# A change to a kernel

A Trainium2 kernel in Tile for eight cores. Each change is traced through the code before it is run; then its result is given, and at the end why.

## The inputs

From the reference program:

~~~python
D_MODEL = 1024
BATCH = 1
SEQ = 512
DEPTH = 1
D_MIX = D_MODEL
D_CONV = 512
N_CONV_GROUPS = 8
CONV_WIDTH = 3
N_HEADS = 8
HEAD_DIM = 64
D_ATTN = N_HEADS * HEAD_DIM
D_IN = 3 * D_CONV + 3 * D_ATTN
MOBA_BLOCK = 256
MOBA_TOPK = 3
Q_CHUNK = 64
N_GROUPS = 4
EXPERTS_PER_GROUP = 8
N_EXPERTS = N_GROUPS * EXPERTS_PER_GROUP
TOP_K_INNER = 2
D_EXPERT = 512
DISPATCH_BLOCK = 256
PLE_DIM = 256
LN_EPS = 1e-5
DEEPNORM_ALPHA = (2 * DEPTH) ** 0.25
DEEPNORM_BETA = (8 * DEPTH) ** -0.25
kernel_name = "hymba_conv_moba_hmoe_deepnorm"
_drawn_inputs = setup_float32
def setup_float32(seed: int = 0) -> dict:
    key = jax.random.key(0)
    ks = jax.random.split(key, 20)
    f32 = jnp.float32
    nrm = lambda k, shape, sc: jax.random.normal(k, shape, f32) * sc
    L = DEPTH
    return {
        "x": nrm(ks[0], (BATCH, SEQ, D_MODEL), 1.0),
        "p": nrm(ks[1], (DEPTH, BATCH, SEQ, PLE_DIM), 1.0),
        "w_in": nrm(ks[2], (L, D_MODEL, D_IN), D_MODEL ** -0.5),
        "w_conv": nrm(ks[3], (L, CONV_WIDTH, D_CONV), CONV_WIDTH ** -0.5),
        "w_out": nrm(ks[4], (L, D_MIX, D_MODEL), D_MIX ** -0.5 * DEEPNORM_BETA),
        "ln1_g": 1.0 + nrm(ks[5], (L, D_MODEL), 0.02),
        "ln1_b": nrm(ks[6], (L, D_MODEL), 0.02),
        "w_router_g": nrm(ks[7], (L, D_MODEL, N_GROUPS), D_MODEL ** -0.5),
        "b_router_g": nrm(ks[8], (L, N_GROUPS), 0.01),
        "w_router_e": nrm(ks[9], (L, D_MODEL, N_EXPERTS), D_MODEL ** -0.5),
        "b_router_e": nrm(ks[10], (L, N_EXPERTS), 0.01),
        "w_gate": nrm(ks[11], (L, N_EXPERTS, D_MODEL, D_EXPERT), D_MODEL ** -0.5),
        "w_up": nrm(ks[12], (L, N_EXPERTS, D_MODEL, D_EXPERT), D_MODEL ** -0.5),
        "w_down": nrm(ks[13], (L, N_EXPERTS, D_EXPERT, D_MODEL), D_EXPERT ** -0.5 * DEEPNORM_BETA),
        "w_ple_gate": nrm(ks[14], (L, D_MODEL, D_MODEL), D_MODEL ** -0.5),
        "w_ple_proj": nrm(ks[15], (L, PLE_DIM, D_MODEL), PLE_DIM ** -0.5 * DEEPNORM_BETA),
        "ln2_g": 1.0 + nrm(ks[16], (L, D_MODEL), 0.02),
        "ln2_b": nrm(ks[17], (L, D_MODEL), 0.02),
    }
def setup_float32(seed=0):
    import zlib
    import numpy as np
    out = dict(_drawn_inputs(seed))
    spreads = {}
    factors = {'b_router_g': 21.743, 'b_router_e': 8.0, 'ln2_g': 8.181, 'ln2_b': 8.22}
    for name, (base, spread) in spreads.items():
        noise = np.random.default_rng([zlib.crc32(name.encode()), seed]).standard_normal(out[name].shape)
        drawn = base * np.exp(spread * noise) if base else spread * noise
        out[name] = __import__('jax').numpy.asarray(drawn.astype(out[name].dtype))
    for name, factor in factors.items():
        out[name] = (out[name] * factor).astype(out[name].dtype)
    return out
def setup_inputs():
    return {k: jnp.asarray(v).astype(jnp.bfloat16) for k, v in setup_float32(0).items()}
~~~

## The kernel

This version passes the check below. Parts that the changes do not touch are left out, as marked.

~~~python
import math
import concourse.bass as bass
from concourse import mybir
from concourse.kernels.custom_comms.operand import DstId, get_peer_info, remote_transfer
from concourse.libnrt import ArmIdentity
BF = mybir.dt.bfloat16
F32 = mybir.dt.float32
I32 = mybir.dt.int32
U32 = mybir.dt.uint32
ALU = mybir.AluOpType
ACT = mybir.ActivationFunctionType
AX = mybir.AxisListType
G = [list(range(8))]
ALPHA = 2.0 ** 0.25
EPS = 1e-5
CAP = 64
DEPTH = 6
BATCH_A = 15
BATCH_B = 6
BATCH_C = 1
WARM_RS1 = 0
WARM_ROUTER = 3
WARM_WALL = 6
NEG = -1.0e30
CORES = ("core_a", "core_b", "hbm")
def input_shard_spec():
    return {
        "w_gate": (None, CORES, None, None),
        "w_up": (None, CORES, None, None),
        "w_down": (None, CORES, None, None),
        "w_ple_gate": (None, None, CORES),
        "w_ple_proj": (None, None, CORES),
    }
def kernel(tc, ins, outs):
# ... lines 35 to 40 left out
    def order(later, earlier, sync=False):
        later = getattr(later, "ins", later)
        earlier = getattr(earlier, "ins", earlier)
        cls = mybir.DependencyClass.Sync if sync else mybir.DependencyClass.NoSync
        tc.add_manual_dep(later, earlier.name, mybir.DependencyInfo(cls, mybir.DependencyReason.DATA), reason="order")
    with tc.sbuf_pool(name="big", bufs=1) as big, tc.sbuf_pool(name="wk", bufs=2) as wk:
        nc.scalar.preload_act_table_set("natural_log_exp_and_others")
        ones = big.tile([128, 128], BF, name="ones")
        nc.gpsimd.memset(ones[:], 1.0)
        ident = big.tile([128, 128], BF, name="ident")
# ... lines 51 to 53 left out
        zer = big.tile([128, 512], BF, name="zer")
        nc.vector.memset(zer[:], 0.0)
        cmask = big.tile([128, 128], BF, name="cmask")
# ... lines 57 to 59 left out
        triu = big.tile([128, 128], BF, name="triu")
# ... lines 61 to 63 left out
        iotas = big.tile([128, 64], BF, name="iotas")
        nc.gpsimd.iota(iotas[:], pattern=[[1, 64]], base=1, channel_multiplier=0, allow_small_or_imprecise_dtypes=True)
        hsel = big.tile([2, 128], BF, name="hsel")
# ... lines 67 to 75 left out
        iou = big.tile([64, 32], U32, name="iou")
        nc.gpsimd.iota(iou[:], pattern=[[1, 32]], base=0, channel_multiplier=0)
        pair = big.tile([128, 128], F32, name="pair")
# ... lines 79 to 83 left out
        sgn = big.tile([128, 1], F32, name="sgn")
        nc.vector.memset(sgn[0:64], 1.0)
        nc.vector.memset(sgn[64:128], -1.0)
        sel = big.tile([128, 4, 64], BF, name="sel")
        nc.vector.memset(sel[:], 0.0)
        selr = big.tile([128, 16], F32, name="selr")
# ... lines 90 to 94 left out
        epst = big.tile([128, 1], F32, name="epst")
        nc.vector.memset(epst[:], EPS)
        lnat = big.tile([128, 1], F32, name="lnat")
        nc.vector.memset(lnat[:], math.log(ALPHA))
        def P(i):
            return tc.keep_in_program_order(i)
        def mm(*a, **k):
            return P(nc.tensor.matmul(*a, **k))
        def tr(*a, **k):
            return P(nc.tensor.transpose(*a, **k))
        part2 = big.tile([128, 4, 1024], BF, name="part2")
        xs = []
        for t in range(4):
            xt_ = big.tile([128, 1024], BF, name=f"x{t}", tag=f"x{t}")
            P(nc.sync.dma_start(out=xt_[:], in_=x[t * 128 : (t + 1) * 128, :]))
            xs.append(xt_)
        wi = big.tile([128, 8, 6, 64], BF, name="wi", tag="wi")
# ... lines 112 to 114 left out
        wo = big.tile([128, 1024], BF, name="wo", tag="wo")
# ... lines 116 to 118 left out
        wcv = big.tile([128, 3], BF, name="wcv")
# ... lines 120 to 123 left out
        wcf = big.tile([128, 3], F32, name="wcf")
        nc.gpsimd.tensor_copy(out=wcf[0:64, :], in_=wcv[0:64, :])
        cdg = big.tile([128, 3, 64], BF, name="cdg")
# ... lines 127 to 134 left out
        gbr = big.tile([2, 4, 512], BF, name="gbr")
        for i, n in enumerate(("ln1_g", "ln1_b", "ln2_g", "ln2_b")):
            nc.gpsimd.dma_start(out=gbr[:, i, :], in_=ins[n][0].rearrange("(h d) -> h d", h=2))
        wre = big.tile([128, 2, 4, 32], BF, name="wre")
        wrg = big.tile([128, 2, 4, 4], BF, name="wrg")
        with nc.allow_non_contiguous_dma(reason="tiny"):
            nc.gpsimd.dma_start(out=wre[:], in_=ins["w_router_e"][0].rearrange("(h p j) e -> p h j e", h=2, j=4))
            nc.gpsimd.dma_start(out=wrg[:], in_=ins["w_router_g"][0].rearrange("(h p j) e -> p h j e", h=2, j=4))
        wr = big.tile([128, 8, 40], BF, name="wr")
# ... lines 144 to 146 left out
        rb = big.tile([1, 40], BF, name="rb")
# ... lines 148 to 150 left out
        wga = big.tile([128, 4, 8, 512], BF, name="wga")
        wua = big.tile([128, 4, 8, 512], BF, name="wua")
        wda = big.tile([128, 4, 4, 1024], BF, name="wda")
        wg, wu, wd = ([w[:, e] for e in range(4)] for w in (wga, wua, wda))
        p_sb = big.tile([128, 4, 256], BF, name="p_sb")
        wpp = big.tile([128, 2, 128], BF, name="wpp")
        wpg = big.tile([128, 8, 128], BF, name="wpg")
        queue = []
        def pieces(tile_, src, n):
            k = tile_.shape[1]
            for i in range(n):
                sl = slice(i * k // n, (i + 1) * k // n)
                queue.append((tile_[:, sl, :], src[:, sl, :]))
        queue.append((wpp[:], ins["w_ple_proj"][0].rearrange("(p k) c -> p k c", k=2)))
        queue.append(
            (
                wpg[:].rearrange("p (h j) c -> p h j c", h=2),
                ins["w_ple_gate"][0].rearrange("(h p j) c -> p h j c", h=2, j=4),
            )
        )
        queue.append((p_sb[:], ins["p"][0, 0].rearrange("(t q) d -> q t d", q=128)))
        for e in range(4):
            pieces(wg[e], ins["w_gate"][0, e].rearrange("(k p) f -> p k f", p=128), 4)
            pieces(wu[e], ins["w_up"][0, e].rearrange("(k p) f -> p k f", p=128), 4)
        for cs, n in ((slice(0, 512), 2), (slice(512, 768), 1), (slice(768, 1024), 1)):
            for e in range(4):
                src = ins["w_down"][0, e].rearrange("(k p) d -> p k d", p=128)
                pieces(wd[e][:, :, cs], src[:, :, cs], n)
        issued = []
        def weights(n, gate=None):
            for i in range(n):
                if not queue:
                    return
                dst, src = queue.pop(0)
                d = P(nc.sync.dma_start(out=dst, in_=src))
                if len(issued) >= DEPTH:
                    order(d, issued[-DEPTH], sync=True)
                if gate is not None and i == 0:
                    order(d, gate, sync=True)
                issued.append(d)
        weights(BATCH_A)
        pv_id = nc.vector.partition_id()
        pg_id = nc.gpsimd.partition_id()
        selx = big.tile([128, 4, 64], BF, name="selx")
# ... lines 195 to 197 left out
        xT = big.tile([128, 8, 512], BF, name="xT")
        qT = big.tile([64, 512], BF, name="qT")
        kT = big.tile([64, 512], BF, name="kT")
        v_sb = big.tile([128, 4, 64], BF, name="v_sb")
        mixT = big.tile([128, 512], BF, name="mixT")
        gb = {n: big.tile([128, 512], BF, name=n) for n in ("ln1_g", "ln1_b", "ln2_g", "ln2_b")}
        with tc.psum_pool(name="ps1", bufs=2) as ps:
            def warm1(n):
                wt = ps.tile([128, 512], F32, name="wt1", tag="po", bufs=1)
                for i in range(n):
                    mm(wt[:], lhsT=zer[:, 0:128], rhs=zer[:], start=(i == 0), stop=(i == n - 1))
            warm1(5)
            for t in range(4):
                pta = ps.tile([128, 5, 128], BF, name="xta", tag="tp")
                ptb = ps.tile([128, 3, 128], BF, name="xtb", tag="mm")
# ... lines 213 to 217 left out
            def project(outs_, k0, k1):
                for k in range(k0, k1):
                    for half, (ap, s) in enumerate(outs_):
                        mm(
                            ap[half * 64 : half * 64 + 64, :],
                            lhsT=wi[:, k, s, :],
                            rhs=xT[:, k, :],
                            start=(k == 0),
                            stop=(k == 7),
                        )
            pq = ps.tile([128, 512], F32, name="pq", tag="tp")
            pk = ps.tile([128, 512], F32, name="pk", tag="tp")
# ... lines 230 to 232 left out
            scA = ps.tile([128, 512], F32, name="scA", tag="scA", bufs=1)
            scB = ps.tile([128, 512], F32, name="scB", tag="scB", bufs=1)
            scC = ps.tile([128, 256], F32, name="scC", tag="scC", bufs=1)
            sc = [scB[:, 384:512], scC[:, :], scB[:, 0:384], scA[:, :]]
            pr, ri = [None] * 4, [None] * 4
            def scores(t):
                n = (t + 1) * 128
                mm(sc[t], lhsT=qT[:, t * 128 : n], rhs=kT[:, 0:n], start=True, stop=False)
                mm(sc[t][:, t * 128 : n], lhsT=ident[:], rhs=cmask[:], start=False, stop=True)
            nms = [wk.tile([128, 1], F32, name=f"nm{t}") for t in range(4)]
            def row_max(t):
                P(nc.vector.tensor_reduce(out=nms[t][:], in_=sc[t], axis=AX.X, op=ALU.max, negate=True))
            def softmax(t):
                pr[t] = big.tile([128, (t + 1) * 128], BF, name=f"pr{t}")
                rs = wk.tile([128, 1], F32, name=f"rs{t}")
                P(
                    nc.scalar.activation(
                        out=pr[t][:], in_=sc[t], func=ACT.Exp, bias=nms[t][:], scale=1.0, accum_out=rs[:]
                    )
                )
                r = wk.tile([128, 1], F32, name=f"ri{t}")
                P(nc.vector.reciprocal(out=r[:], in_=rs[:]))
                ri[t] = big.tile([128, 128], BF, name=f"dg{t}")
                P(nc.vector.tensor_scalar(out=ri[t][:], in0=ident[:], scalar1=r[:], scalar2=None, op0=ALU.mult))
            pTs_ = [None] * 4
            def probs_t(t, tag):
                ptp = ps.tile([128, 4, 128], F32, name="ptp", tag=tag, bufs=1 if tag == "scB" else 2)
                for kb in range(t + 1):
                    mm(ptp[:, kb, :], lhsT=pr[t][:, kb * 128 : (kb + 1) * 128], rhs=ri[t][:], start=True, stop=True)
                pT = big.tile([128, 4, 128], BF, name=f"pT{t}")
                if t < 1:
                    P(nc.vector.tensor_copy(out=pT[:, 0 : t + 1, :], in_=ptp[:, 0 : t + 1, :]))
                else:
                    P(nc.scalar.copy(out=pT[:, 0 : t + 1, :], in_=ptp[:, 0 : t + 1, :]))
                pTs_[t] = pT
            def values(t):
                n = (t + 1) * 128
                for kb in range(t + 1):
                    mm(
                        po[0:64, t * 128 : n],
                        lhsT=v_sb[:, kb, :],
                        rhs=pTs_[t][:, kb, :],
                        start=(kb == 0),
                        stop=(kb == t),
                    )
            pvT = ps.tile([128, 512], F32, name="pvT", tag="mm")
            pcb = ps.tile([128, 512], F32, name="pcb", tag="mm")
# ... lines 280 to 287 left out
            vT = big.tile([64, 512], BF, name="vT")
            P(nc.scalar.copy(out=vT[:], in_=pvT[0:64, :]))
            cbs = big.tile([128, 512], F32, name="cbs", tag="fc")
            P(nc.scalar.copy(out=cbs[64:128, :], in_=pcb[64:128, :]))
            pch = ps.tile([128, 512], F32, name="pch", tag="po", bufs=1)
            pcc = ps.tile([128, 512], F32, name="pcc", tag="tp")
# ... lines 294 to 296 left out
            ccs = big.tile([64, 512], F32, name="ccs", tag="fb")
            u = big.tile([64, 514], BF, name="u")
# ... lines 299 to 307 left out
            pvt = ps.tile([128, 4, 64], BF, name="pvt", tag="scA", bufs=1)
# ... lines 309 to 314 left out
            yc = [ps.tile([128, 256], F32, name=f"yc{g}", tag=("scC", "tp")[g], bufs=(1, 2)[g]) for g in range(2)]
            for g in range(2):
# ... lines 317 to 325 left out
                P(
                    nc.vector.tensor_tensor(
                        out=mixT[64:128, cs], in0=yc[g][64:128, :], in1=cbs[64:128, cs], op=ALU.mult
                    )
                )
            po = ps.tile([128, 512], F32, name="po", tag="po", bufs=1)
            for t in (3, 2, 0, 1):
                values(t)
            for g in range(2):
                cs = slice(g * 256, (g + 1) * 256)
                P(nc.scalar.copy(out=mixT[0:64, cs], in_=po[0:64, cs]))
        ps_cm = tc.psum_pool(name="ps2", bufs=2, reuse_waits="tile")
        ps = ps_cm.__enter__()
        def warm(n, cols=512):
            if n == 0:
                return
            wt = ps.tile([128, 512], F32, name="wt", tag="b")
            for i in range(n):
                mm(wt[:, 0:cols], lhsT=zer[:, 0:128], rhs=zer[:, 0:cols], start=(i == 0), stop=(i == n - 1))
        part1 = big.tile([128, 4, 1024], BF, name="part1")
        rs1 = big.tile([128, 4, 1024], BF, name="rs1")
        for h in range(2):
            for t in range(4):
                if t < 2:
                    pm = ps.tile([128, 512], F32, name="pm", tag="b")
                else:
                    pm = ps.tile([128, 512], F32, name="pm", tag="c", bufs=3)
                mm(pm[:], lhsT=mixT[:, t * 128 : (t + 1) * 128], rhs=wo[:, h * 512 : (h + 1) * 512], start=True, stop=True)
                dst = part1[:, t, h * 512 : (h + 1) * 512]
                if t % 2 == 0:
                    last_pm = nc.vector.tensor_scalar(out=dst, in0=pm[:], scalar1=1.0 / ALPHA, scalar2=None, op0=ALU.mult)
                else:
                    last_pm = nc.scalar.mul(out=dst, in_=pm[:], mul=1.0 / ALPHA)
        PIECES = ((0, 0, 512), (1, 0, 256), (1, 256, 256))
        mark = big.tile([1, 8], F32, name="mark")
        marks = iter(range(8))
        def marker():
            i = next(marks)
            return P(nc.gpsimd.memset(mark[:, i : i + 1], 0.0))
        def send_partial(c, src, dst, i):
            h, c0, n = PIECES[i]
            return c.remote_dma_broadcast_einops(
                dst[:, :, h * 512 + c0 : h * 512 + c0 + n],
                src[:, :, h * 512 + c0 : h * 512 + c0 + n],
                remote_sem=c.sems[i],
                rearrange="R (S p) t c -> S (R p) t c",
                sizes={"t": 4, "p": 16},
            )
        def wait_partials(c, dst, i, tot):
            h, c0, n = PIECES[i]
            c.wait_inc(c.sems[i], tot, acquire=[dst[:, :, h * 512 + c0 : h * 512 + c0 + n]])
        def sum_partials(dst, i, acc, last):
            h, c0, n = PIECES[i]
            rows = slice(h * 64, (h + 1) * 64)
            for c1 in range(c0, c0 + n, 256):
                for t in range(4):
                    mm(
                        acc[c1 // 256][rows, :],
                        lhsT=sel[:, t, :],
                        rhs=dst[:, t, h * 512 + c1 : h * 512 + c1 + 256],
                        start=False,
                        stop=(last and t == 3),
                    )
        def layer_norm(z, g, b, dst, wa, wb):
            st = wk.tile([128, 2, 6], F32, name="st")
            for c in range(2):
                nc.vector.bn_stats(out=st[:, c, :], in_=z[c][:])
            mv = wk.tile([128, 3], F32, name="mv")
            nc.vector.bn_aggr(out=mv[:, 0:2], in_=st[:])
            nc.vector.tensor_tensor(out=mv[:, 2:3], in0=mv[:, 0:1], in1=sgn[:], op=ALU.mult)
            pp = ps.tile([128, 3], F32, name="pp", tag="sm", bufs=1)
            warm(wa)
            mm(pp[:], lhsT=pair[:], rhs=mv[:], start=True, stop=True)
            warm(wb)
            ms = wk.tile([128, 3], F32, name="ms")
            nc.vector.tensor_copy(out=ms[:], in_=pp[:])
            var = wk.tile([128, 1], F32, name="var")
            nc.vector.scalar_tensor_tensor(
                out=var[:], in0=ms[:, 2:3], scalar=ms[:, 2:3], in1=ms[:, 1:2], op0=ALU.mult, op1=ALU.add
            )
            lv = wk.tile([128, 1], F32, name="lv")
            nc.scalar.activation(out=lv[:], in_=var[:], func=ACT.Ln, bias=epst[:], scale=ALPHA * ALPHA)
            rstd = wk.tile([128, 1], F32, name="rstd")
            nc.scalar.activation(out=rstd[:], in_=lv[:], func=ACT.Exp, scale=-0.5, bias=lnat[:])
            a = big.tile([128, 512], F32, name="za", tag="fa")
            for c in range(2):
                cs = slice(c * 256, (c + 1) * 256)
                nc.vector.scalar_tensor_tensor(
                    out=a[:, cs], in0=z[c][:], scalar=ms[:, 0:1], in1=g[:, cs], op0=ALU.subtract, op1=ALU.mult
                )
            for dc, cs in dst:
                nc.vector.scalar_tensor_tensor(
                    out=dc, in0=a[:, cs], scalar=rstd[:], in1=b[:, cs], op0=ALU.mult, op1=ALU.add
                )
            return a, rstd
        def broadcast_gb(i, n):
            pgb = ps.tile([128, 512], F32, name="pgb", tag="b")
            mm(pgb[:], lhsT=hsel[:], rhs=gbr[:, i, :], start=True, stop=True)
            if i == 0:
                nc.vector.tensor_copy(out=gb[n][:], in_=pgb[:])
            else:
                P(nc.scalar.copy(out=gb[n][:], in_=pgb[:]))
        acc1 = [ps.tile([128, 256], F32, name="acc", tag=f"acc{c}", bufs=1) for c in range(2)]
        def base(acc, rhs, rows=slice(0, 128), start=False):
            for c in range(2):
                mm(
                    acc[c][rows, :],
                    lhsT=ident[:, 0 : rows.stop - rows.start],
                    rhs=rhs[:, c * 256 : (c + 1) * 256],
                    start=start,
                    stop=False,
                )
        with tc.collective(replica_groups=G, shared_outs=[rs1[:]], sems=len(PIECES)) as c:
            tot = [send_partial(c, part1, rs1, i) for i in range(len(PIECES))]
            weights(BATCH_B, marker())
            for c0 in range(2):
                for t in range(4):
                    for h in range(2):
                        mm(
                            acc1[c0][h * 64 : (h + 1) * 64, :],
                            lhsT=selx[:, t, :],
                            rhs=xs[t][:, h * 512 + c0 * 256 : h * 512 + c0 * 256 + 256],
                            start=(t == 0),
                            stop=False,
                        )
            broadcast_gb(0, "ln1_g")
            broadcast_gb(1, "ln1_b")
            pTs = big.tile([128, 2, 4, 128], BF, name="pTs")
            pTp = ps.tile([128, 2, 4, 128], BF, name="pTp", tag="sm", bufs=1)
            for k in range(2):
                for t in range(4):
                    tr(pTp[:, k, t, :], p_sb[:, t, :].rearrange("p (q k) -> p k q", k=2)[:, k, :], ident[:])
            P(nc.vector.tensor_copy(out=pTs[:], in_=pTp[:]))
            for i in range(len(PIECES)):
                wait_partials(c, rs1, i, tot[i])
                sum_partials(rs1, i, acc1, True)
        x1b = big.tile([128, 512], BF, name="x1b")
        ppj = ps.tile([128, 4, 128], F32, name="ppj", tag="c", bufs=3)
        for t in range(4):
            for k in range(2):
                mm(ppj[:, t, :], lhsT=pTs[:, k, t, :], rhs=wpp[:, k, :], start=(k == 0), stop=(k == 1))
        pjs = big.tile([128, 4, 128], F32, name="pjs", tag="fc")
        P(nc.scalar.mul(out=pjs[:], in_=ppj[:], mul=0.5 / ALPHA))
        a1, rstd1 = layer_norm(acc1, gb["ln1_g"], gb["ln1_b"], [(x1b[:], slice(0, 512))], 3, 2)
        broadcast_gb(2, "ln2_g")
        broadcast_gb(3, "ln2_b")
        every = big.tile([128, 4, 1024], BF, name="every", tag="wi")
        wall = big.tile([128, 4, 32], BF, name="wall")
        plr = big.tile([128, 8, 128], BF, name="plr")
        nc.vector.memset(plr[64:128], 0.0)
        cc_ = tc.collective(replica_groups=G, shared_outs=[every[:], wall[:], plr[0:64]], sems=4)
        c = cc_.__enter__()
        tot = []
        for h in range(2):
            got = c.remote_dma_broadcast_einops(
                every[:, :, h * 512 : (h + 1) * 512],
                x1b[h * 64 : (h + 1) * 64, :],
                remote_sem=c.sems[(0, 3)[h]],
                repeat="R (t p) c -> S (R p) t c",
                sizes={"t": 4, "p": 16},
            )
            tot.append(got)
        weights(BATCH_C, marker())
        x1Tp = ps.tile([128, 4, 128], BF, name="x1Tp", tag="sm", bufs=1)
        x1v = x1b[:].rearrange("p (q j) -> p j q", j=4)
        for j in range(4):
            tr(x1Tp[:, j, :], x1v[:, j, :], ident[:])
        warm(2)
        x1To = big.tile([128, 4, 128], BF, name="x1To")
        nc.vector.tensor_copy(out=x1To[:], in_=x1Tp[:])
        pl = ps.tile([64, 40], F32, name="pl", tag="sm", bufs=1)
        mm(pl[:], lhsT=ones[0:1, 0:64], rhs=rb[:], start=True, stop=False)
        for k in range(8):
            h, j = k // 4, k % 4
            mm(pl[:], lhsT=x1To[:, j, h * 64 : (h + 1) * 64], rhs=wr[:, k, :], start=False, stop=(k == 7))
        gtop = big.tile([64, 8], F32, name="gtop")
        nc.vector.max(out=gtop[:], in_=pl[:, 32:40])
        ngm = big.tile([64, 1], F32, name="ngm")
        nc.vector.tensor_scalar(out=ngm[:], in0=gtop[:, 0:1], scalar1=-1.0, scalar2=None, op0=ALU.mult)
        ge = big.tile([64, 4], F32, name="ge")
        gs = big.tile([64, 1], F32, name="gs")
        nc.scalar.activation(out=ge[:], in_=pl[:, 32:36], func=ACT.Exp, bias=ngm[:], scale=1.0, accum_out=gs[:])
        gidx = big.tile([64, 8], U32, name="gidx")
        nc.vector.max_index(out=gidx[:], in_max=gtop[:], in_values=pl[:, 32:40])
        pen = big.tile([64, 4], F32, name="pen")
# ... lines 511 to 513 left out
        ml = big.tile([64, 4, 8], F32, name="ml")
        nc.vector.scalar_tensor_tensor(
# ... lines 516 to 519 left out
            op0=ALU.mult,
            op1=ALU.add,
        )
        mlf = ml[:].rearrange("p g e -> p (g e)")
        etop = big.tile([64, 8], F32, name="etop")
        nc.vector.max(out=etop[:], in_=mlf)
        eidx = big.tile([64, 8], U32, name="eidx")
        nc.vector.max_index(out=eidx[:], in_max=etop[:], in_values=mlf)
        e2 = big.tile([64, 1], F32, name="e2")
        e2i = nc.scalar.activation(out=e2[:], in_=etop[:, 0:1], func=ACT.Exp, bias=etop[:, 1:2], scale=-1.0)
        eq = big.tile([64, 2, 32], F32, name="eq")
# ... lines 531 to 536 left out
        dn = big.tile([64, 1], F32, name="dn")
        nc.vector.tensor_scalar(out=dn[:], in0=e2[:], scalar1=1.0, scalar2=gs[:], op0=ALU.add, op1=ALU.mult)
        wt1 = big.tile([64, 32], F32, name="wt1")
        gate_op = nc.vector.scalar_tensor_tensor(
            out=wt1[:], in0=eq[:, 1], scalar=e2[:], in1=eq[:, 0], op0=ALU.mult, op1=ALU.add
        )
        rdn = big.tile([64, 1], F32, name="rdn")
        nc.vector.reciprocal(out=rdn[:], in_=dn[:])
        wtok = big.tile([64, 32], BF, name="wtok")
        wtok_op = nc.vector.tensor_scalar(out=wtok[:], in0=wt1[:], scalar1=rdn[:], scalar2=None, op0=ALU.mult)
        n = c.remote_dma_broadcast_einops(
            wall[:],
            wtok[:],
            remote_sem=c.sems[1],
            repeat="R (t p) c -> S (R p) t c",
            sizes={"t": 4, "p": 16},
        )
        weights(len(queue), gate_op)
        warm(WARM_WALL - 2)
        for h in range(2):
            c.wait_inc(c.sems[(0, 3)[h]], tot[h], acquire=[every[:, :, h * 512 : (h + 1) * 512]])
        x1T = xT
        def transpose_tokens(h, g):
            pt = ps.tile([128, 4, 256], BF, name="x1tp", tag="cb"[h], bufs=(3, 2)[h])
            for t in range(2):
                src = every[:, g * 2 + t, h * 512 : (h + 1) * 512].rearrange("p (q j) -> p j q", j=4)
                for j in range(4):
                    tr(pt[:, j, t * 128 : (t + 1) * 128], src[:, j, :], ident[:])
            eng = nc.vector.tensor_copy if (h, g) == (1, 0) else nc.scalar.copy
            return P(eng(out=x1T[:, h * 4 : h * 4 + 4, g * 256 : (g + 1) * 256], in_=pt[:]))
        pgt = ps.tile([128, 4, 128], F32, name="pgt", tag="acc0", bufs=1)
        def ple_gate(t):
            for k in range(8):
                mm(
                    pgt[:, t, :],
                    lhsT=x1T[:, k, t * 128 : (t + 1) * 128],
                    rhs=wpg[:, k, :],
                    start=(k == 0),
                    stop=(k == 7),
                )
        order(transpose_tokens(0, 0), e2i)
        transpose_tokens(0, 1)
        warm(2)
        transpose_tokens(1, 0)
        ev3 = transpose_tokens(1, 1)
        ple_gate(0)
        c.wait_inc(c.sems[1], n, acquire=[wall[:]])
        mask = big.tile([128, 4, 4], BF, name="mask")
        nc.vector.tensor_scalar(
            out=mask[:], in0=wall[:, :, bass.ds(pv_id * 4, 4)], scalar1=0.0, scalar2=None, op0=ALU.is_gt
        )
        wsel = big.tile([128, 4, 4], F32, name="wsel")
# ... lines 589 to 591 left out
        ppos = ps.tile([128, 4, 4], F32, name="ppos", tag="sm", bufs=1)
        mm(ppos[:], lhsT=triu[:], rhs=mask[:], start=True, stop=False)
        for t in range(3):
            mm(
                ppos[:, t + 1 : 4, :],
                lhsT=ones[:],
                rhs=mask[:, t : t + 1, :].broadcast_to([128, 3 - t, 4]),
                start=False,
                stop=(t == 2),
            )
        sb = big.tile([128, 16], BF, name="sb")
        maskf = mask[:].rearrange("p t e -> p (t e)")
        pposf = ppos[:].rearrange("p t e -> p (t e)")
        nc.vector.scalar_tensor_tensor(out=sb[:], in0=pposf, scalar=1.0, in1=maskf, op0=ALU.add, op1=ALU.mult)
        ple_gate(1)
        ple_gate(2)
        ple_gate(3)
        order(nc.scalar.preload_act_table_set("silu_and_others"), ev3)
        slot = big.tile([128, 16], F32, name="slot")
        cmx = big.tile([1, 1], F32, name="cmx")
        cnt = big.tile([1, 1], I32, name="cnt")
        def dispatch():
            disp = big.tile([128, 4, 256], BF, name="disp", tag="x0")
# ... lines 615 to 626 left out
            dw = big.tile([128, 4, 256], BF, name="dw", tag="x1")
# ... lines 628 to 634 left out
        def combine_weights(dw, cw):
            cwp = ps.tile([128, 2, 4, 128], BF, name="cwp", tag="sm", bufs=1)
            for pr_ in range(2):
                for t in range(4):
                    tr(cwp[:, pr_, t, :], dw[:, t, pr_ * 128 : (pr_ + 1) * 128], ident[:])
            nc.vector.tensor_copy(out=cw[:], in_=cwp[:])
        disp, dw = dispatch()
        nc.vector.scalar_tensor_tensor(out=slot[:], in0=pposf, scalar=1.0, in1=maskf, op0=ALU.add, op1=ALU.mult)
        mall = big.tile([128, 4, 32], BF, name="mall")
        nc.vector.tensor_scalar(out=mall[:], in0=wall[:], scalar1=0.0, scalar2=None, op0=ALU.is_gt)
        xe = part1[:, 0:2, :].rearrange("p a (k s) -> p (a k) s", s=256)
        pls = big.tile([128, 4, 128], BF, name="pls")
        hid = big.tile([128, 4, 4, 64], BF, name="hid")
        cw = big.tile([128, 2, 4, 128], BF, name="cw")
        def experts():
            for g in range(2):
                for kk in range(2):
                    pg = ps.tile([128, 4, 128], F32, name="pg", tag="c", bufs=3)
                    for j in range(4):
                        k = kk * 4 + j
                        for t in range(4):
                            mm(
                                pg[:, j, :],
                                lhsT=every[:, t, k * 128 : (k + 1) * 128],
                                rhs=disp[:, t, g * 128 : (g + 1) * 128],
                                start=(t == 0),
                                stop=(t == 3),
                            )
                    dst = xe[:, kk * 4 : kk * 4 + 4, g * 128 : (g + 1) * 128]
                    if kk % 2 == 0:
                        P(nc.vector.tensor_copy(out=dst, in_=pg[:]))
                    else:
                        P(nc.scalar.copy(out=dst, in_=pg[:]))
                if g == 0:
                    sgm = big.tile([128, 4, 128], F32, name="sgm", tag="fb")
                    P(nc.scalar.activation(out=sgm[:], in_=pgt[:], func=ACT.Tanh, scale=0.5))
            P(
                nc.vector.scalar_tensor_tensor(
                    out=pls[:], in0=sgm[:], scalar=1.0, in1=pjs[:], op0=ALU.add, op1=ALU.mult
                )
            )
            n_ple = c.remote_dma_broadcast_einops(
                plr[0:64],
                pls[:],
                remote_sem=c.sems[2],
                rearrange="R (S p) t c -> S (t p) R c",
                sizes={"t": 4, "p": 16},
            )
            for e in range(4):
                pgu = ps.tile([128, 2, 4, 64], F32, name="pgu", tag="b")
                for j, w in ((0, wg[e]), (1, wu[e])):
                    for f in range(4):
                        for k in range(8):
                            mm(
                                pgu[:, j, f, :],
                                lhsT=w[:, k, f * 128 : (f + 1) * 128],
                                rhs=xe[:, k, e * 64 : (e + 1) * 64],
                                start=(k == 0),
                                stop=(k == 7),
                            )
                sg = wk.tile([128, 4, 64], F32, name="sg")
                nc.scalar.activation(out=sg[:], in_=pgu[:, 0], func=ACT.Silu)
                nc.vector.tensor_tensor(out=hid[:, e], in0=sg[:], in1=pgu[:, 1], op=ALU.mult)
                if e == 0:
                    combine_weights(dw, cw)
            return n_ple
        ysb = part1[:, 2:4, :]
        def down(pr_, cs):
            n = cs.stop - cs.start
            py = ps.tile([128, 512], F32, name="py", tag="c", bufs=3)
            for j in range(2):
                for f in range(4):
                    mm(
                        py[j * 64 : (j + 1) * 64, 0:n],
                        lhsT=hid[:, pr_ * 2 + j, f, :],
                        rhs=wd[pr_ * 2 + j][:, f, cs],
                        start=(f == 0),
                        stop=(f == 3),
                    )
            if pr_ == 0:
                nc.vector.tensor_copy(out=ysb[:, pr_, cs], in_=py[:, 0:n])
            else:
                nc.scalar.copy(out=ysb[:, pr_, cs], in_=py[:, 0:n])
        n_ple = experts()
        pcnt = ps.tile([128, 32], F32, name="pcnt", tag="acc0", bufs=1)
        for t in range(4):
# ... lines 721 to 723 left out
        x1f = big.tile([128, 512], F32, name="x1f", tag="wo")
        P(nc.gpsimd.tensor_scalar(out=x1f[:], in0=a1[:], scalar1=rstd1[:], scalar2=None, op0=ALU.mult))
        P(nc.gpsimd.tensor_tensor(out=x1f[:], in0=x1f[:], in1=gb["ln1_b"][:], op=ALU.add))
        rlo = big.tile([128, 512], BF, name="rlo")
        P(nc.gpsimd.tensor_tensor(out=rlo[:], in0=x1f[:], in1=x1b[:], op=ALU.subtract))
        c.wait_inc(c.sems[2], n_ple, acquire=[plr[0:64]])
        cc_.__exit__(None, None, None)
        acc2 = [ps.tile([128, 256], F32, name="acc", tag=f"acc{c}", bufs=1) for c in range(2)]
        with tc.collective(replica_groups=G, shared_outs=[rs1[:]], sems=len(PIECES)) as c:
            tot = []
            def columns(i):
                h, c0, n = PIECES[i]
                return slice(h * 512 + c0, h * 512 + c0 + n), n
            def downs(i):
                for pr_ in range(2):
                    down(pr_, columns(i)[0])
            def combine(i):
                cs, n = columns(i)
                for t in range(4):
                    if t < 2:
                        pc = ps.tile([128, 512], F32, name="pc", tag="b")
                    else:
                        pc = ps.tile([128, 512], F32, name="pc", tag="c", bufs=3)
                    for pr_ in range(2):
                        mm(pc[:, 0:n], lhsT=cw[:, pr_, t, :], rhs=ysb[:, pr_, cs], start=(pr_ == 0), stop=(pr_ == 1))
                    if t % 2 == 1:
                        P(nc.scalar.copy(out=part2[:, t, cs], in_=pc[:, 0:n]))
                    else:
                        P(nc.vector.tensor_copy(out=part2[:, t, cs], in_=pc[:, 0:n]))
                tot.append(send_partial(c, part2, rs1, i))
            downs(0)
            downs(1)
            combine(0)
            downs(2)
            combine(1)
            combine(2)
            for g in range(2):
                half = plr[:, g * 4 : g * 4 + 4, :].rearrange("p r c -> p (r c)")
                base(acc2, half, slice(g * 64, (g + 1) * 64), start=True)
            base(acc2, x1b[:])
            base(acc2, rlo[:])
            for i, (h, c0, n) in enumerate(PIECES):
                wait_partials(c, rs1, i, tot[i])
        def residual_norm(src):
            for i in range(len(PIECES)):
                sum_partials(src, i, acc2, True)
            ob = [big.tile([128, 256], BF, name=f"ob{c}") for c in range(2)]
            dst = [(ob[c][:], slice(c * 256, (c + 1) * 256)) for c in range(2)]
            layer_norm(acc2, gb["ln2_g"], gb["ln2_b"], dst, 0, 0)
            return ob
        fin = part1
        OUT_PIECES = ((0, 0, 0, 2), (0, 0, 2, 2), (1, 0, 0, 4), (0, 256, 0, 4), (1, 256, 0, 4))
        def write_out():
            for h, c0, t0, nt in OUT_PIECES:
                ts, cs = slice(t0, t0 + nt), slice(h * 512 + c0, h * 512 + c0 + 256)
                nc.sync.dma_start(out=out[0].rearrange("(t q) d -> q t d", q=128)[:, ts, cs], in_=fin[:, ts, cs])
        def rank_of(arm):
            return arm.logical % 8
        by_logical = {}
        for k in range(512):
            a = ArmIdentity(k, n=512)
            by_logical[(a.node_id_4, a.logical)] = a
        def route(arm):
            home = by_logical[(arm.node_id_4, arm.logical - rank_of(arm))]
            return get_peer_info(arm.pa, home.pa)
        ob = residual_norm(rs1)
        with tc.collective(replica_groups=G, shared_outs=[part1[:]], sems=len(OUT_PIECES)) as c:
            for arm in tc.SwitchCoreId([mybir.EngineType.Pool], n=512):
                to = route(arm)
                r = rank_of(arm)
                engines = [i for i in range(16) if to.peer_dma_mask >> i & 1]
                for g, (h, c0, t0, nt) in enumerate(OUT_PIECES):
                    n = len(engines) // nt
                    c.remote_dma_fused(
                        [
                            remote_transfer(
                                dst_ids=[DstId(rid=to.peer_routing_id, pnc=to.peer_pid)],
                                dma_engine_mask=sum(1 << k for k in engines[i * n : (i + 1) * n]),
                                remote_sem=c.sems[g].sem,
                                src=ob[c0 // 256][h * 64 + t * 16 : h * 64 + t * 16 + 16, :],
                                dst=fin[r * 16 : (r + 1) * 16, t, h * 512 + c0 : h * 512 + c0 + 256],
                            )
                            for i, t in enumerate(range(t0, t0 + nt))
                        ]
                    )
                if r == 0:
                    senders = [by_logical[(arm.node_id_4, arm.logical + r)] for r in range(8)]
                    for g, (h, c0, t0, nt) in enumerate(OUT_PIECES):
                        c.wait_inc(
                            c.sems[g],
                            sum(bin(route(a).peer_dma_mask).count("1") for a in senders),
                            acquire=[part1[:, t0 : t0 + nt, h * 512 + c0 : h * 512 + c0 + 256]],
                        )
            write_out()
        nmax = nc.values_load(cnt[:, :], min_val=0, max_val=512)
        with tc.If(nmax > CAP):
            nc.vector.memset(part2[:], 0.0)
            with tc.For_i(0, (nmax - 1) // CAP, 1):
                nc.vector.tensor_scalar(out=slot[:], in0=slot[:], scalar1=-float(CAP), scalar2=None, op0=ALU.add)
                nc.vector.tensor_copy(out=sb[:], in_=slot[:])
                disp2, dw2 = dispatch()
                cw2 = big.tile([128, 4, 2, 128], BF, name="cw2", tag="x2")
                cwp2 = ps.tile([128, 2, 4, 128], BF, name="cwp2", tag="sm", bufs=1)
# ... lines 827 to 830 left out
                hid2 = big.tile([128, 4, 4, 64], BF, name="hid2", tag="x3")
                with tc.For_i(0, 8, 1) as k:
                    pg = ps.tile([128, 256], F32, name="pg2", tag="c", bufs=3)
# ... lines 834 to 842 left out
                with tc.For_i(0, 4, 1) as e:
                    with tc.For_i(0, 4, 1) as f:
                        pgu = ps.tile([128, 2, 64], F32, name="pgu2", tag="b")
# ... lines 846 to 854 left out
                        sg = wk.tile([128, 64], F32, name="sg2")
# ... lines 856 to 866 left out
                for h in range(2):
                    for pr_ in range(2):
                        py = ps.tile([128, 512], F32, name="py2", tag="c", bufs=3)
                        for j in range(2):
                            for f in range(4):
                                mm(
                                    py[j * 64 : (j + 1) * 64, :],
                                    lhsT=hid2[:, pr_ * 2 + j, f, :],
                                    rhs=wd[pr_ * 2 + j][:, f, h * 512 : h * 512 + 512],
                                    start=(f == 0),
                                    stop=(f == 3),
                                )
                        nc.vector.tensor_copy(out=ysb2[:, pr_, :], in_=py[:])
                    with tc.For_i(0, 4, 1) as t:
                        pc = ps.tile([128, 512], F32, name="pc2", tag="c", bufs=3)
                        for pr_ in range(2):
                            mm(
                                pc[:],
                                lhsT=cw2[:, bass.ds(t, 1), pr_, :].squeeze(1),
                                rhs=ysb2[:, pr_, :],
                                start=(pr_ == 0),
                                stop=(pr_ == 1),
                            )
                        po2 = part2[:, bass.ds(t, 1), h * 512 : h * 512 + 512].squeeze(1)
                        nc.vector.tensor_tensor(out=po2, in0=po2, in1=pc[:], op=ALU.add)
            with tc.collective(replica_groups=G, shared_outs=[every[:]], sems=1) as c:
                n = c.remote_dma_broadcast_einops(
                    every[:],
                    part2[:],
                    remote_sem=c.sems[0],
                    rearrange="R (S p) t c -> S (R p) t c",
                    sizes={"t": 4, "p": 16},
                )
                c.wait_inc(c.sems[0], n, acquire=[every[:]])
            ob = residual_norm(every)
            with tc.collective(replica_groups=G, shared_outs=[part1[:]], sems=1) as c:
                n = sum(
                    c.remote_dma_broadcast_einops(
                        fin[:, :, h * 512 + k * 256 : h * 512 + k * 256 + 256],
                        ob[k][h * 64 : (h + 1) * 64, :],
                        remote_sem=c.sems[0],
                        repeat="R (t p) c -> S (R p) t c",
                        sizes={"t": 4, "p": 16},
# ... lines 910 to 912 left out
                )
                c.wait_inc(c.sems[0], n, acquire=[part1[:]])
                write_out()
        ps_cm.__exit__(None, None, None)
~~~

## The check

Each version is built for the chip and then run in the instruction-level simulator with its race detector on. The run must end, and the outputs must be finite and agree with the reference within bounds. A version can fail by a data race, a semaphore race, a deadlock, NaN or inf, wrong values, a read of memory that it has not written, or a refusal by the build. The simulator fills memory that was never written with NaN and refuses most reads of bytes that still belong to an earlier tile. Tile gives a tile its slot at its first write; tiles of one tag take their slots in the order in which the code first writes them, while other ready work may be reordered; a deadlock over slots is found when the kernel is built.

## Change 1, to the kernel above

~~~diff
--- before.py
+++ after.py
@@ -172,7 +172,7 @@
         for e in range(4):
             pieces(wg[e], ins["w_gate"][0, e].rearrange("(k p) f -> p k f", p=128), 4)
             pieces(wu[e], ins["w_up"][0, e].rearrange("(k p) f -> p k f", p=128), 4)
-        for cs, n in ((slice(0, 512), 2), (slice(512, 768), 1), (slice(768, 1024), 1)):
+        for cs, n in ((slice(0, 512), 2), (slice(512, 896), 1), (slice(896, 1024), 1)):
             for e in range(4):
                 src = ins["w_down"][0, e].rearrange("(k p) d -> p k d", p=128)
                 pieces(wd[e][:, :, cs], src[:, :, cs], n)
@@ -356,14 +356,15 @@
                     last_pm = nc.vector.tensor_scalar(out=dst, in0=pm[:], scalar1=1.0 / ALPHA, scalar2=None, op0=ALU.mult)
                 else:
                     last_pm = nc.scalar.mul(out=dst, in_=pm[:], mul=1.0 / ALPHA)
-        PIECES = ((0, 0, 512), (1, 0, 256), (1, 256, 256))
+        PIECES1 = ((0, 0, 512), (1, 0, 256), (1, 256, 256))
+        PIECES2 = ((0, 0, 512), (1, 0, 384), (1, 384, 128))
         mark = big.tile([1, 8], F32, name="mark")
         marks = iter(range(8))
         def marker():
             i = next(marks)
             return P(nc.gpsimd.memset(mark[:, i : i + 1], 0.0))
-        def send_partial(c, src, dst, i):
-            h, c0, n = PIECES[i]
+        def send_partial(c, src, dst, i, piece):
+            h, c0, n = piece
             return c.remote_dma_broadcast_einops(
                 dst[:, :, h * 512 + c0 : h * 512 + c0 + n],
                 src[:, :, h * 512 + c0 : h * 512 + c0 + n],
@@ -371,21 +372,24 @@
                 rearrange="R (S p) t c -> S (R p) t c",
                 sizes={"t": 4, "p": 16},
             )
-        def wait_partials(c, dst, i, tot):
-            h, c0, n = PIECES[i]
+        def wait_partials(c, dst, i, piece, tot):
+            h, c0, n = piece
             c.wait_inc(c.sems[i], tot, acquire=[dst[:, :, h * 512 + c0 : h * 512 + c0 + n]])
-        def sum_partials(dst, i, acc, last):
-            h, c0, n = PIECES[i]
+        def sum_partials(dst, piece, acc):
+            h, c0, n = piece
             rows = slice(h * 64, (h + 1) * 64)
-            for c1 in range(c0, c0 + n, 256):
+            c1 = c0
+            while c1 < c0 + n:
+                c2 = min(c0 + n, c1 // 256 * 256 + 256)
                 for t in range(4):
                     mm(
-                        acc[c1 // 256][rows, :],
+                        acc[c1 // 256][rows, c1 % 256 : c1 % 256 + c2 - c1],
                         lhsT=sel[:, t, :],
-                        rhs=dst[:, t, h * 512 + c1 : h * 512 + c1 + 256],
+                        rhs=dst[:, t, h * 512 + c1 : h * 512 + c2],
                         start=False,
-                        stop=(last and t == 3),
+                        stop=(t == 3),
                     )
+                c1 = c2
         def layer_norm(z, g, b, dst, wa, wb):
             st = wk.tile([128, 2, 6], F32, name="st")
             for c in range(2):
@@ -435,8 +439,8 @@
                     start=start,
                     stop=False,
                 )
-        with tc.collective(replica_groups=G, shared_outs=[rs1[:]], sems=len(PIECES)) as c:
-            tot = [send_partial(c, part1, rs1, i) for i in range(len(PIECES))]
+        with tc.collective(replica_groups=G, shared_outs=[rs1[:]], sems=len(PIECES1)) as c:
+            tot = [send_partial(c, part1, rs1, i, piece) for i, piece in enumerate(PIECES1)]
             weights(BATCH_B, marker())
             for c0 in range(2):
                 for t in range(4):
@@ -456,9 +460,9 @@
                 for t in range(4):
                     tr(pTp[:, k, t, :], p_sb[:, t, :].rearrange("p (q k) -> p k q", k=2)[:, k, :], ident[:])
             P(nc.vector.tensor_copy(out=pTs[:], in_=pTp[:]))
-            for i in range(len(PIECES)):
-                wait_partials(c, rs1, i, tot[i])
-                sum_partials(rs1, i, acc1, True)
+            for i, piece in enumerate(PIECES1):
+                wait_partials(c, rs1, i, piece, tot[i])
+                sum_partials(rs1, piece, acc1)
         x1b = big.tile([128, 512], BF, name="x1b")
         ppj = ps.tile([128, 4, 128], F32, name="ppj", tag="c", bufs=3)
         for t in range(4):
@@ -553,7 +557,7 @@
         )
         weights(len(queue), gate_op)
         warm(WARM_WALL - 2)
-        for h in range(2):
+        def wait_tokens(h):
             c.wait_inc(c.sems[(0, 3)[h]], tot[h], acquire=[every[:, :, h * 512 : (h + 1) * 512]])
         x1T = xT
         def transpose_tokens(h, g):
@@ -574,9 +578,10 @@
                     start=(k == 0),
                     stop=(k == 7),
                 )
+        wait_tokens(0)
         order(transpose_tokens(0, 0), e2i)
         transpose_tokens(0, 1)
-        warm(2)
+        wait_tokens(1)
         transpose_tokens(1, 0)
         ev3 = transpose_tokens(1, 1)
         ple_gate(0)
@@ -729,10 +734,10 @@
         c.wait_inc(c.sems[2], n_ple, acquire=[plr[0:64]])
         cc_.__exit__(None, None, None)
         acc2 = [ps.tile([128, 256], F32, name="acc", tag=f"acc{c}", bufs=1) for c in range(2)]
-        with tc.collective(replica_groups=G, shared_outs=[rs1[:]], sems=len(PIECES)) as c:
+        with tc.collective(replica_groups=G, shared_outs=[rs1[:]], sems=len(PIECES2)) as c:
             tot = []
             def columns(i):
-                h, c0, n = PIECES[i]
+                h, c0, n = PIECES2[i]
                 return slice(h * 512 + c0, h * 512 + c0 + n), n
             def downs(i):
                 for pr_ in range(2):
@@ -747,26 +752,26 @@
                     for pr_ in range(2):
                         mm(pc[:, 0:n], lhsT=cw[:, pr_, t, :], rhs=ysb[:, pr_, cs], start=(pr_ == 0), stop=(pr_ == 1))
                     if t % 2 == 1:
-                        P(nc.scalar.copy(out=part2[:, t, cs], in_=pc[:, 0:n]))
+                        ev = P(nc.scalar.copy(out=part2[:, t, cs], in_=pc[:, 0:n]))
                     else:
                         P(nc.vector.tensor_copy(out=part2[:, t, cs], in_=pc[:, 0:n]))
-                tot.append(send_partial(c, part2, rs1, i))
+                tot.append(send_partial(c, part2, rs1, i, PIECES2[i]))
+                return ev
             downs(0)
+            combine(0)
             downs(1)
-            combine(0)
             downs(2)
             combine(1)
-            combine(2)
+            order(nc.scalar.preload_act_table_set("natural_log_exp_and_others"), combine(2))
             for g in range(2):
                 half = plr[:, g * 4 : g * 4 + 4, :].rearrange("p r c -> p (r c)")
                 base(acc2, half, slice(g * 64, (g + 1) * 64), start=True)
             base(acc2, x1b[:])
             base(acc2, rlo[:])
-            for i, (h, c0, n) in enumerate(PIECES):
-                wait_partials(c, rs1, i, tot[i])
-        def residual_norm(src):
-            for i in range(len(PIECES)):
-                sum_partials(src, i, acc2, True)
+            for i, piece in enumerate(PIECES2):
+                wait_partials(c, rs1, i, piece, tot[i])
+                sum_partials(rs1, piece, acc2)
+        def residual_norm():
             ob = [big.tile([128, 256], BF, name=f"ob{c}") for c in range(2)]
             dst = [(ob[c][:], slice(c * 256, (c + 1) * 256)) for c in range(2)]
             layer_norm(acc2, gb["ln2_g"], gb["ln2_b"], dst, 0, 0)
@@ -786,7 +791,7 @@
         def route(arm):
             home = by_logical[(arm.node_id_4, arm.logical - rank_of(arm))]
             return get_peer_info(arm.pa, home.pa)
-        ob = residual_norm(rs1)
+        ob = residual_norm()
         with tc.collective(replica_groups=G, shared_outs=[part1[:]], sems=len(OUT_PIECES)) as c:
             for arm in tc.SwitchCoreId([mybir.EngineType.Pool], n=512):
                 to = route(arm)
@@ -898,7 +903,9 @@
                     sizes={"t": 4, "p": 16},
                 )
                 c.wait_inc(c.sems[0], n, acquire=[every[:]])
-            ob = residual_norm(every)
+            for piece in PIECES1:
+                sum_partials(every, piece, acc2)
+            ob = residual_norm()
             with tc.collective(replica_groups=G, shared_outs=[part1[:]], sems=1) as c:
                 n = sum(
                     c.remote_dma_broadcast_einops(
~~~

### Trace

1. The hunks, in the diff's order.
   - Weight queue: the `w_down` column slices become 0:512, 512:896 and 896:1024 of `wd`, with piece counts still 2, 1, 1.
   - `PIECES` splits into `PIECES1` (the old values) and `PIECES2` (512, 384, 128). `send_partial`, `wait_partials` and `sum_partials` take a piece; `sum_partials` now walks by 256-column boundaries of `acc`.
   - Collective 1 uses `PIECES1` on `rs1`, `acc1` and three semaphores.
   - The two token waits (sems 0 and 3, `every`) become `wait_tokens(h)`, called before each half's transposes; one `warm(2)` (tag "b") goes.
   - Collective 2 uses `PIECES2`; `combine(0)` moves before `downs(1)`, `combine` returns `ev`, and an activation-table preload is added.
   - `sum_partials` on `rs1` and `acc2` moves into collective 2; `residual_norm` loses its argument.
   - The overflow path calls `sum_partials(every, piece, acc2)` itself.

2. Weight slices: are all bytes of `wd` still loaded before `down` reads them? For each e, 0:512 is cut in two along k (k 0:2, 2:4), then 512:896 and 896:1024 cover all four k. The union is 0:1024 with no hole. The queue length remains 3 + 32 + 8 + 4 + 4 = 51, so `BATCH_A`, `BATCH_B`, `BATCH_C` and `weights(len(queue), gate_op)` issue the same counts. `columns(1)` is slice(512, 896) and `columns(2)` is slice(896, 1024), the same boundaries as the loads. Tile orders each load before its readers, and the slice APs stay inside the 1024 columns.

3. Names. The printed uses of `PIECES` are in the helper functions, `columns`, both collectives and the residual loop; each is replaced. `OUT_PIECES` is a separate name. `ev` is assigned at t = 1 and t = 3, so `return ev` yields the t = 3 scalar copy. `order` takes `.ins` when present, and `ev3` already passes a value of `P(...)` through the same call.

4. `sum_partials` by hand.
   - `PIECES1[0]` = (0, 0, 512): c1 = 0, c2 = min(512, 256) = 256, target `acc[0][0:64, 0:256]`, source columns 0:256. Then c1 = 256, c2 = 512, target `acc[1][0:64, 0:256]`, source 256:512. End.
   - `PIECES1[2]` = (1, 256, 256): c2 = 512, target `acc[1][64:128, 0:256]`, source 768:1024.
   - `PIECES2[1]` = (1, 0, 384): c2 = 256, target `acc[0][64:128, 0:256]`, source 512:768; then c1 = 256, c2 = min(384, 512) = 384, target `acc[1][64:128, 0:128]`, source 768:896.
   - `PIECES2[2]` = (1, 384, 128): c2 = 512, target `acc[1][64:128, 128:256]`, since 384 % 256 = 128 and 128 + 128 = 256; source 896:1024.
   Widths of `out` and `rhs` agree on every trip, and the loop advances each time.

5. Accumulation state. Could an accumulate overwrite a sum instead of adding? `base(acc2, half, ..., start=True)` runs for rows 0:64 and then 64:128 over all 256 columns. The Trainium skill's PSUM page says a starting matmul clears bits only in the bank and quadrants it writes; the second call clears quadrants 2 and 3, not 0 and 1. Afterwards all columns carry set bits, and `x1b`, `rlo` and every partial use `start=False`, so they add. The partial-column `stop=True` on 0:128 of `acc[1]` before the add to 128:256 matters little: the same page says the last-matmul flag behaves like zero. `acc1` is likewise started over all its columns by t = 0.

6. Collective 2 waits. Each piece has one broadcast on `c.sems[i]`, and `tot[i]` is appended in the order combine(0), combine(1), combine(2), so index i matches. `wait_partials` acquires columns 0:512, 512:896 or 896:1024 of `rs1`, and the following `sum_partials` reads exactly that range. Could the interleaving make a core wait before it sends? All three `combine` calls, with their sends, precede the first wait in the code, and none of them reads `rs1`. The sequence wait, sum, wait, sum is the one collective 1 writes. The sends read 512, 384 and 128 columns of `part2`, disjoint, so later evacuations do not touch bytes still being sent.

7. The `combine(0)` move and the slots. Tag "c" has three slots, "b" two. `downs(0)` takes c, c; `combine(0)` takes b, b, c, c; `downs(1)` c, c; `downs(2)` c, c; `combine(1)` b, b, c, c; then `combine(2)`. Does any slot wait on something later? The fourth "c" tile is `pc` at t = 3 and needs the first `py` evacuated. That copy into `ysb` needs only the `py` matmuls, already ahead on TensorE, and `pc` reads `ysb` from both `py` copies anyway. Each later slot is likewise freed by a VectorE or ScalarE copy of an earlier tile. Operands exist: `ysb[:, :, 0:512]` comes from `downs(0)`, and `cw` was written in `experts` at e = 0. The 384-wide matmul is 1536 bytes per partition, inside one 2 KiB bank. No cycle appears.

8. The added preload. Its ordering edge places it after the t = 3 copy of `combine(2)`. Can a Silu still follow it in the main path? `combine` needs `ysb`, which needs all of `hid`, which needs every Silu; Tanh feeds `pls` earlier still, and program order on its copies holds. Later ScalarE work in the main path is Ln and Exp, which the ScalarE page lists in that set. A missing load before another function is something that page says the compiler normally inserts, and the old path also had to switch between these sets.

9. Token waits. `wait_tokens` reads `tot` and `c` when called. At that moment `tot` holds the two x1 counts and `c` is `cc_`'s object; `tot = []` and the new `c` come later. `wait_tokens(0)` acquires columns 0:512 of `every`, and `transpose_tokens(0, g)` reads `h * 512` with h = 0, only that half. `wait_tokens(1)` precedes the h = 1 transposes. The expert matmuls read both halves after both. The wall send remains before all these waits, so no core withholds data from a peer. The removed `warm(2)` wrote a scratch tile nobody reads; its "b" slot merely rotates one fewer time.

10. Overflow path. `every` is acquired for all columns, then `PIECES1` sums all 1024 into `acc2`, adding to what the first pass left, and `residual_norm()` reads `acc2`. The arithmetic is the same set of products that `residual_norm(every)` issued. Parts of that path and of `dispatch` are left out, but the changed lines there do not depend on them.

11. Weighing. No fault survives. The riskiest new access is the accumulation of the 384-column piece across `acc2[0]` and `acc2[1]`; `c2 = min(c0 + n, c1 // 256 * 256 + 256)` keeps it within each accumulator, and `wait_partials` acquires just those columns first. The residual doubt is whether the broadcast helper accepts a 384-column piece, which the Trainium skill does not say. The forecast is a pass.

Verdict before the run: it passes the check (chance of passing: 88 in 100).

### Result

The version deadlocked.

~~~text
concourse.bass_interp.DeadlockException: Deadlock detected!
Core 0, ins I-1268, InstLoadActFuncSet from kernel.py::765 deadlocked waiting for instruction I-1284, InstTensorCopy from kernel.py::755 to start in instruction I-1268
Core 0, ins I-1276, InstTensorCopy from kernel.py::755 deadlocked waiting for instruction I-1268, InstLoadActFuncSet from kernel.py::765 to start in instruction I-1276
Core 0, ins I-1284, InstTensorCopy from kernel.py::755 deadlocked waiting for instruction I-1276, InstTensorCopy from kernel.py::755 to start in instruction I-1284
Core 0, ins I-1285, InstRemoteDMABroadcastHostgenTriggerAnt from kernel.py::368 deadlocked waiting for instruction I-1284, InstTensorCopy from kernel.py::755 to complete in instruction I-1285
Core 0, ins I-1285, InstRemoteDMABroadcastHostgenTriggerAnt from kernel.py::368 deadlocked waiting for instruction I-1276, InstTensorCopy from kernel.py::755 to complete in instruction I-1285
Core 0, ins I-1294, InstRemoteWaitInc from kernel.py::377 deadlocked waiting for instruction I-1285, InstRemoteDMABroadcastHostgenTriggerAnt from kernel.py::368 to start in instruction I-1294
Core 0, ins I-1295, InstMatmult from kernel.py::102 deadlocked waiting for instruction I-1294, InstRemoteWaitInc from kernel.py::377 to complete in instruction I-1295
Core 0, ins I-1296, InstMatmult from kernel.py::102 deadlocked waiting for instruction I-1294, InstRemoteWaitInc from kernel.py::377 to complete in instruction I-1296
Core 0, ins I-1296, InstMatmult from kernel.py::102 deadlocked waiting for instruction I-1295, InstMatmult from kernel.py::102 to start in instruction I-1296
Core 0, ins I-1297, InstMatmult 
~~~

## Trying a fix

The first three lines of the message form a ring: the preload I-1268 of line 765 waits for the copy I-1284 of line 755, that copy for the copy I-1276, and I-1276 for I-1268. Python evaluates the arguments of `order` from left to right, so `preload_act_table_set` creates I-1268 before `combine(2)` creates its t = 1 and t = 3 ScalarE copies, I-1276 and I-1284. The added edge then puts the earlier instruction behind a later one. The send I-1285, the wait I-1294 and the matmuls I-1295 and I-1296 only hang on that ring; the message is cut at I-1297. The change's line `order(nc.scalar.preload_act_table_set(...), combine(2))` set it off. A repair can create the copies first. The other printed `order` calls name existing instructions.

~~~diff
--- before.py
+++ after.py
@@ -763,5 +763,6 @@
             downs(2)
             combine(1)
-            order(nc.scalar.preload_act_table_set("natural_log_exp_and_others"), combine(2))
+            last_ev = combine(2)
+            order(nc.scalar.preload_act_table_set("natural_log_exp_and_others"), last_ev)
             for g in range(2):
                 half = plr[:, g * 4 : g * 4 + 4, :].rearrange("p r c -> p (r c)")
~~~

With `last_ev` bound first, both copies precede the preload in the code and the edge points forward, as for the Silu preload with `ev3`. Tiles, slots, semaphores and counts stay as they were. Later ScalarE work of the main path is Ln and Exp. What remains is a second fault behind the ring: the 384-column and 128-column pieces and the sums inside collective 2 never ran to the end. Their ranges and counts agree, so a pass is likely. Chance of passing: 89 in 100.

The patched version stopped with an error in the simulator.

~~~text
concourse.bass_interp.WorkerFailure: Worker process crashed during simulation: 1 (exit code 1), 2 (exit code 1), 3 (exit code 1), 4 (exit code 1), 5 (exit code 1), 7 (exit code 1), 8 (exit code 1)
Worker 1 raised RuntimeError: I-1313: start=False matmul into acc_1171 outside an open accumulation group in that PSUM bank (none started, already stopped, or the data belongs to another group): missing start=True?
(The other workers' errors are in this exception's `raised`, and on stderr.)
~~~

### A second try, on top of the first

The first try cured its fault: the ring is gone, and a fault behind it shows. Worker 1's I-1313 is a `start=False` matmul into `acc_1171` with no open group. Counting on from the first message's I-1294 (wait) and I-1295 (matmul), piece 0 takes eight matmuls, to I-1302, and piece 1, after wait I-1303, takes I-1304 to I-1311; after wait I-1312, I-1313 opens piece 2. By then the 384-column piece has sent `stop=(t == 3)` into `acc2[1]` rows 64:128, columns 0:128, closing the group in that bank and those rows; piece 2 still adds columns 128:256. The change's `PIECES2` and `stop` lines set it off. A repair can stop only where the walk reaches the accumulator's end; `sum_partials` alone decides that.

~~~diff
--- before.py
+++ after.py
@@ -388,5 +388,5 @@
                         rhs=dst[:, t, h * 512 + c1 : h * 512 + c2],
                         start=False,
-                        stop=(t == 3),
+                        stop=(t == 3 and c2 % 256 == 0),
                     )
                 c1 = c2
~~~

In `PIECES2`, c2 runs 256 and 512, then 256 and 384, then 512, so only the 384 step loses its stop and piece 2 closes rows 64:128 of `acc2[1]`. `PIECES1` keeps every stop. The risk is that the last stop names columns 128:256 only, yet the failure shows a partial stop reaching the other columns. The overflow sums still add after a stop, as in the passing kernel. Chance of passing: 90 in 100.

The patched version passed the check.

The pass confirms both readings: the ring closed by the order of creation, and `acc2[1]` rows 64:128 stopped too early. The first edit cures the deadlock. The second changes only a stop flag, so it quiets the check and leaves the sums that a chip would form as they were. The second try names the change's `stop` line as well, but that line alone changed nothing: the old condition was `last and t == 3`, and every caller passed `last` as true. The cut at column 384 in `PIECES2` made a stop fall on part of the columns. Neither gives up a part of the change. In the overflow branch, `sum_partials(every, piece, acc2)` still adds after stops. The patched version was not run on a chip.

## Why change 1 failed

An order edge may not make an instruction wait for one recorded after it that is itself held behind it. The code and the first message together give this. Before the change no such preload stood here, and the printed `order` line with `ev3` names an instruction recorded earlier.

The run of the first try showed a second rule: a `start=False` matmul whose group the check follows needs an accumulation group still open in its bank and rows, and such a matmul's stop on part of the columns closes it for the rest. Before the change, in the main path, each half of the rows of each accumulator was summed in one step of `sum_partials`, over all its 256 columns, so it was stopped once, at its end. The Trainium skill's PSUM page says that the last-matmul flag has no observable effect on hardware, so this second rule is the check's.

On a chip. The build stops while the instructions are being ordered, so no program exists and nothing reaches a chip.

The trace in hindsight. Step 8 failed: "Its ordering edge places it after the t = 3 copy of `combine(2)`." It assumed that the load was recorded after the copies and never evaluated the arguments in Python's order. The older line with `ev3` gave the contrast, since `ev3` was assigned earlier.

Step 3 checked only that `ev` is the t = 3 copy, which is right, and not when it is recorded. Step 7's "No cycle appears" covered slots alone.

Step 5 saw the second fault and let it go: the partial-column `stop=True` before the add to 128:256 "matters little". That holds for the bits in PSUM, but the check follows open groups too, and the patched version had to hold the stop back until `c2` reached the accumulator's end. Step 11's "No fault survives" was therefore false on both counts.

Step 6 asked whether a core might wait before it sends. `wait_inc` here only declares a count and itself holds no engine; the later accesses to the acquired columns of `rs1` wait. Its finding stands, as do step 2's total of 51 and step 4's column ranges.

To carry over. When a change adds an order edge, check that the instruction waited for is not itself held behind the one that waits, above all when it is recorded later and kept in program order. Where both are created inside one call's arguments, evaluate the arguments left to right to find which is recorded first. When it recuts the pieces summed into an accumulator, check, for the sake of the check's open groups, that only the last piece of the group to reach a bank's rows carries the stop.
